# A change to a kernel

A Trainium2 kernel in raw Bass. Each change is traced through the code before it is run; then its result is given, and at the end why.

## The inputs

From the reference program:

~~~python
D_MODEL = 1024
BATCH = 1
SEQ = 256
DEPTH = 2
N_MIXERS = 2
RET_QK_DIM = 256
RET_HEADS = D_MODEL // RET_QK_DIM
RET_V_DIM = 2 * RET_QK_DIM
RET_QK = RET_HEADS * RET_QK_DIM
RET_V = RET_HEADS * RET_V_DIM
RET_CHUNK = 128
ROPE_BASE = 10000.0
DILATED_PAIRS = ((128, 1), (512, 4), (2048, 16))
ATT_GROUPS = 3
ATT_HEAD_DIM = 64
ATT_HEADS = D_MODEL // ATT_HEAD_DIM
ATT_GROUP_W = ATT_HEADS * ATT_HEAD_DIM
BAND_BLOCK = 128
NUM_BUCKETS = 32
MAX_DISTANCE = 2048
D_FF = ((8 * D_MODEL + 3 * 256 - 1) // (3 * 256)) * 256
DEEPNORM_ALPHA = (2 * DEPTH) ** 0.25
DEEPNORM_BETA = (8 * DEPTH) ** -0.25
LN_EPS = 1e-5
GN_EPS = 1e-5
GRID_W = 64
CTX_LEN = 256
N_EVEN = (DEPTH + 1) // 2
N_ODD = DEPTH // 2
C_HYENA = D_MODEL // 2
C_NA = D_MODEL - C_HYENA
NA_HEAD_DIM = 32
NA_HEADS = C_NA // NA_HEAD_DIM
NA_WIN_R = 8
NA_WIN_C = 16
NA_QB = 16
NA_BAND = NA_QB + NA_WIN_C
HYENA_ORDER = 2
HYENA_SHORT = 3
HYENA_EMB = 33
HYENA_BANDS = (HYENA_EMB - 1) // 2
HYENA_FILTER_HID = 64
def setup_inputs(seed=0):
    out = dict(first_inputs(seed))
    for name, value in second_inputs(seed + 1).items():
        if name != "x":
            out[name + "_2"] = value
    return out
def setup_inputs(seed=0):
    import zlib
    import numpy as np
    out = dict(_drawn_inputs(seed))
    spreads = {}
    factors = {'rel_bias': 2.976,
     'hy_f_b1_2': 2.698,
     'hy_f_b2_2': 2.713,
     'hy_f_freq_2': 8.0,
     'na_rpb_2': 2.863,
     'b_router_2': 2.837,
     'final_g_2': 8.535,
     'hy_short_b_2': 2.808}
    for name, (base, spread) in spreads.items():
        noise = np.random.default_rng([zlib.crc32(name.encode()), seed]).standard_normal(out[name].shape)
        drawn = base * np.exp(spread * noise) if base else spread * noise
        out[name] = __import__('jax').numpy.asarray(drawn.astype(out[name].dtype))
    for name, factor in factors.items():
        out[name] = (out[name] * factor).astype(out[name].dtype)
    return out
~~~

## The kernel

This version passes the check below. Parts that the changes do not touch are left out, as marked.

~~~python
from contextlib import ExitStack
import numpy as np
import concourse.bass as bass
from concourse import mybir
F32 = mybir.dt.float32
ALU = mybir.AluOpType
ACT = mybir.ActivationFunctionType
AX_X = mybir.AxisListType.X
P = 128
T = 256
TT = T // P
D = 1024
KD = D // P
RING = 3
# ... lines 15 to 18 left out
ITEMS = 12
SLOT = 2048
BANK = 512
# ... lines 22 to 32 left out
EXPERTS, FEXP = 8, 3584
# ... lines 34 to 57 left out
COL_AT = {}
_n = 0
for _name, _count in COLS:
    COL_AT[_name] = _n
    _n += _count
N_COLS = _n
class At:
    def __init__(self, i=None, e=None):
        self.i, self.e = i, e
    def plus(self, value, per_i, per_e=0):
        if self.i is not None:
            value = value + self.i * per_i
        if self.e is not None:
            value = value + self.e * per_e
        return value
HERE = At()
# ... lines 74 to 78 left out
        for name, count in stages:
            self.base[name] = total
            total += count
    def after(self, stage, k=0):
        return self.base[stage] + k + 1
def build(nc, a, out):
    ctx = ExitStack()
    with ctx:
# ... lines 87 to 105 left out
        cols = sb("cols", [P, N_COLS])
        silu_c = sb("silu_c", [P, KD, 2])
        mod = sb("mod", [P, 4, 16, 2])
        mod_a = sb("mod_a", [P, KD, 2])
        stat = sb("stat", [P, 64])
# ... lines 111 to 124 left out
        ps = ctx.enter_context(nc.psum_tensor("ps", [P, 8, BANK], F32))
        ident, rev, ones, tri, iota = (sq[:, i, :] for i in range(5))
        psf = ps[:, :, :].rearrange("p b n -> p (b n)")
        def carve(at, *shape):
            n = int(np.prod(shape))
            assert at + n <= BIG
            v = big[:, at:at + n]
            if len(shape) == 1:
                return v
            names = "abcd"[:len(shape)]
            kw = {k: s for k, s in zip(names[1:], shape[1:])}
            return v.rearrange(f"p ({' '.join(names)}) -> p {' '.join(names)}", **kw)
        def col(name, i, n=1):
            return cols[:, COL_AT[name] + i:COL_AT[name] + i + n]
        r_raw = carve(0, 8, 2, T)
        r_rot = carve(4096, 8, 2, T)
        r_v = carve(8192, TT, RH * RDV)
        r_gate = carve(12288, TT, RH * RDV)
        r_decay = carve(16384, RH, 384)
        r_rope = carve(17920, 2, T)
# ... lines 145 to 151 stand in the diff
        a_p = hid[:, 0:1152]
        a_pt = hid[:, 1152:2304]
        a_bias = carve(18432, 2, AG, T)
        b_hot = carve(0, 384)
# ... lines 156 to 184 left out
        m_acc = carve(0, TT, D)
        m_yc = carve(2048, D)
        m_sel = carve(3072, TT, P)
        m_selg = carve(3328, TT, P)
        m_selt = carve(3584, T)
        m_x = carve(4096, KD, P)
        m_raw = carve(12288, RING_E - RING, SLOT)
        def raw(s):
            return raw3[:, s, :] if s < RING else m_raw[:, s - RING, :]
        gates_dram = nc.dram_tensor("gate_rows", [1, 4 * D], F32, kind="Internal").ap()
        rows_dram = nc.dram_tensor("bias_rows", [AG * AH, ROWS_W], F32, kind="Internal").ap()
        landed = [sem(f"landed{s}") for s in range(RING_E)]
        ada_used = sem("ada_used")
        hi_ready = sem("hi_ready")
        split_ready = sem("split_ready")
        split_free = sem("split_free")
# ... lines 201 to 204 left out
        aux = {n: sem(f"in_{n}") for n in aux_names}
# ... lines 206 to 222 left out
        x_summed = Signal(sem("x_summed"), [(n, 2) for n in ("mix", "ffn2", "fourier", "moe")])
# ... lines 224 to 239 left out
        m_x_ready = sem("m_x_ready")
        m_x_scaled = sem("m_x_scaled")
        m_x_high = sem("m_x_high")
        m_x_cut = sem("m_x_cut")
        sel_turned = sem("sel_turned")
        yc_ready = sem("yc_ready")
        scattered = sem("scattered")
        shares_added = sem("shares_added")
        ada_ready = sem("ada_ready")
        ada_saved = sem("ada_saved")
# ... lines 250 to 265 left out
        selg_ready = sem("selg_ready")
# ... lines 267 to 271 left out
        def used(stage, n):
            return SPLIT + 2 * (FIRST_BLOCK[stage] + n - ADA) + 2
        block = ctx.enter_context(nc.Block())
        @block.sync
        def _(sp):
# ... lines 277 to 283 stand in the diff
                    sp.wait_ge(split_ready, 2 * (b - n - ADA))
                    if n == 0:
                        sp.wait_ge(x_ready.sem, x_ready.after("m2", 1))
                else:
                    sp.wait_ge(split_ready, at.plus(2 * (b - RING_E - ADA) + 2, 12, 84))
                k = src.shape[1]
                sp.dma_start(raw(SLOT_OF[b]).rearrange("p (k w) -> p k w", k=k), src
                             ).then_inc(landed[SLOT_OF[b]], 16)
            def wide(w, c0, half):
                return w.rearrange("(k p) n -> p k n", p=P)[:, 4 * half:4 * half + 4, bass.ds(c0, 512)]
            def narrow(w, c0):
                return w.rearrange("(k p) n -> p k n", p=P)[:, :, bass.ds(c0, 256)]
            def down(w, k0):
                return w.rearrange("(k p) n -> p k n", p=P)[:, bass.ds(k0, 2), :]
            def load_glu(stage, units, odd, gate, up, dn, at=HERE):
# ... lines 299 to 307 left out
                with sp.Fori(0, units - 2) as i:
                    here = At(i, at.e)
                    n = unit(i + 2, 10, here)
                    for half in range(2):
                        load(stage, n + half, dn((i + 1) * 2 + half), here)
                n = 10 + 6 * (units - 2)
                if odd:
                    load(stage, n, odd[0], at)
                    load(stage, n + 1, odd[1], at)
                    n += 2
                for half in range(2):
                    load(stage, n + half, dn(2 * (units - 1) + half), at)
                if odd:
                    load(stage, n + 2, odd[2], at)
            ada = a["w_ada_2"].rearrange("l (k p) n -> p (l k) n", p=P)
# ... lines 323 to 329 stand in the diff
                                     ).then_inc(landed[b % RING], 16)
            for b in range(8):
                load("ret_in", b, narrow(a["ret_w_in"], b * 256))
            for b in range(16):
# ... lines 334 to 336 left out
            def ffn(stage, layer):
                up = a["ffn_w_up"][layer, :, :]
                dn = a["ffn_w_down"][layer, :, :]
                load_glu(stage, 5, (narrow(up, 2560), narrow(up, FFN + 2560), down(dn, 20)),
                         lambda j, half: wide(up, j * 512, half), lambda j, half: wide(up, j * 512 + FFN, half),
# ... lines 342 to 372 left out
            sp.wait_ge(table_ready, 1)
            count = sp.value_load(table[0:1, ITEMS - 1:ITEMS], min_val=EXPERTS, max_val=ITEMS - 1)
# ... lines 375 to 377 left out
            for b in range(AHEAD):
                sp.wait_ge(split_ready, count * 84 + (2 * (FIRST_BLOCK["moe"] + b - RING_E - ADA) + 2))
                sp.dma_start(raw(b).rearrange("p (k w) -> p k w", k=4), w1[:, 0:4, 0:512]).then_inc(landed[b], 16)
            for t in range(TT):
                sp.wait_ge(x_ready.sem, x_ready.after("fin", t))
                sp.dma_start(out[t * P:(t + 1) * P, :], work[:, t, :]).then_inc(out_done, 16)
            sp.wait_ge(out_done, 16 * TT)
        @block.gpsimd
        def _(pool):
            pool.dma_start(sq[:, :, :], a["squares"]).then_inc(consts_in, 16)
            pool.dma_start(cols[:, :], a["cols"]).then_inc(consts_in, 16)
            pool.dma_start(x_tok[:, :, :], a["x"].rearrange("(t p) d -> p t d", p=P)).then_inc(x_in, 16)
            pool.dma_start(r_decay, a["decay"]).then_inc(aux["ret_consts"], 16)
            pool.dma_start(r_rope, a["rope"]).then_inc(aux["ret_consts"], 16)
            pool.dma_start(router_w[:, :, :], a["w_router_2"].rearrange("(k p) e -> p k e", p=P)
# ... lines 393 to 399 stand in the diff
                pool.dma_start(ln_gb[:, 0, :], gates_dram[0, hl * D:(hl + 1) * D].partition_broadcast(P)
                               ).then_inc(ln_in, 16)
                bias = a["b_ada_2"][hl // 2, (hl % 2) * 3072 + 2048:(hl % 2) * 3072 + 3072]
                pool.dma_start(ln_gb[:, 1, :], bias.partition_broadcast(P)).then_inc(ln_in, 16)
# ... lines 404 to 412 left out
            pool.dma_start(b_hot[0:BUCKETS, :], a["bucket_hot"]).then_inc(aux["bias_consts"], 16)
            pool.dma_start(b_tab[0:BUCKETS, :], a["rel_bias"]).then_inc(aux["bias_consts"], 16)
            pool.dma_start(b_mask[0:AG * AH, :], a["rel_mask"]).then_inc(aux["bias_consts"], 16)
            pool.wait_ge(rows_saved, 1)
            pool.dma_start(rows_dram, b_rows[0:AG * AH, :]).then_inc(aux["rows_out"], 16)
            load_ln(2)
            pool.wait_ge(aux["rows_out"], 16)
# ... lines 420 to 428 left out
            pool.dma_start(y_dft, a["dft"]).then_inc(aux["hyena_in"], 16)
            pool.dma_start(y_win, a["window"]).then_inc(aux["hyena_in"], 16)
            pool.dma_start(y_w3[0:HID, :, :], a["hy_f_w3_2"].rearrange("h (n c) -> h n c", n=4)
                           ).then_inc(aux["hyena_in"], 16)
            pool.dma_start(y_w12[0:EMB, 0, :], a["hy_f_w1_2"]).then_inc(aux["hyena_in"], 16)
            pool.dma_start(y_w12[0:HID, 1, :], a["hy_f_w2_2"]).then_inc(aux["hyena_in"], 16)
            pool.dma_start(y_feat[0:EMB, :], a["features"]).then_inc(aux["hyena_in"], 16)
            pool.wait_ge(hy_dve, 17)
            pool.dma_start(ctx_tok, a["ctx_2"].rearrange("(t p) d -> p t d", p=P)).then_inc(aux["ctx_in"], 16)
            pool.wait_ge(x_ready.sem, x_ready.after("mc", 1))
            pool.dma_start(n_mask, a["window_mask"]).then_inc(aux["n_mask"], 16)
            for h in range(NH):
# ... lines 441 to 447 left out
                if h == 0:
                    pool.wait_ge(aux["n_mask"], 16)
# ... lines 450 to 453 left out
            pool.dma_start(f_cs, a["fourier"]).then_inc(aux["fourier_in"], 16)
# ... lines 455 to 457 left out
            pool.wait_ge(x_summed.sem, x_summed.after("moe", 1))
            pool.dma_start(ln_gb[:, 0, :], a["final_g_2"].partition_broadcast(P)).then_inc(ln_in, 16)
        @block.tensor
        def _(pe):
            mm = nc.tensor.matmul
            def half_block(stage, n, half, at=HERE):
                m = 2 * (FIRST_BLOCK[stage] + n - ADA) + half
                pe.wait_ge(split_ready, at.plus(m + 1, 12, 84))
# ... lines 466 to 472 left out
            def x_tile(k, t):
                return x_hi[:, k, t * P:(t + 1) * P], x_lo[:, k, t * P:(t + 1) * P]
# ... lines 475 to 488 left out
            def project_wide(stage, n, g, tiles, free=True, at=HERE):
                base = PROJ_BASE[stage]
                for t in range(len(tiles)):
                    pe.wait_ge(proj_saved.sem, at.plus(base + g + t + 1, 6))
                for q in range(4):
# ... lines 494 to 499 left out
                    last.then_inc(split_free, 1)
            def accumulate(stage, n, lhs, k0, start, stop, at=HERE, tiles=TT):
                for k in range(2):
                    hi, lo = half_block(stage, n, k, at)
                    for t in range(tiles):
                        for half in range(2):
                            c = slice(half * 512, half * 512 + 512)
                            last = mm3(ps[:, 2 * t + half, :], lhs(k0 + k, t), (hi[:, c], lo[:, c]),
                                       start and k == 0, stop and k == 1)
# ... lines 509 to 515 stand in the diff
                    for q in (q0, q0 + 1):
                        hi, lo = (v.rearrange("p (k w) -> p k w", k=2) for v in half_block(stage, n, q % 2, at))
                        for t in range(tiles):
                            for k in range(2):
                                kk = 2 * q + k
                                last = mm3(ps[:, bank + t, :], lhs(kk, t), (hi[:, k, :], lo[:, k, :]),
                                           kk == 0, kk == KD - 1)
                        last.then_inc(split_free, 1)
                def turn(u, at, width=4):
                    pe.wait_ge(h_ready.sem, at.plus(h_ready.after(stage, u), 1, per_item))
# ... lines 526 to 530 left out
                def gate_free(u, at):
                    pe.wait_ge(silu_done.sem, at.plus(silu_done.after(stage, u) - 1, 1, per_item))
                def up_free(u, at):
                    pe.wait_ge(h_cut.sem, at.plus(h_cut.after(stage, u) - 1, 1, per_item))
                def downs(u, n, start, stop, at, count=2):
                    pe.wait_ge(h_cut.sem, at.plus(h_cut.after(stage, u), 1, per_item))
                    for b in range(count):
                        accumulate(stage, n + b, h_tile, 2 * b, start and b == 0, stop and b == count - 1, at, tiles)
                def unit(u, n, at, first=False):
                    gate_free(u, at)
                    columns(n, 0, 4, at)
                    if u:
                        turn(u - 1, at)
                    columns(n + 1, 2, 4, at)
                    up_free(u, at)
# ... lines 546 to 557 stand in the diff
                    downs(1, 14, False, False, here)
                n = 10 + 6 * (units - 2)
                if odd:
                    gate_free(units, at)
                    w = cut_block(stage, n, at)
                    for t in range(tiles):
                        for k in range(KD):
                            last = mm3(ps[:, 4 + t, 0:T], lhs(k, t), column_tile(w, k, slice(0, T)), k == 0, k == KD - 1)
                    last.then_inc(split_free, 2)
                    turn(units - 1, at)
                    up_free(units, at)
                    w = cut_block(stage, n + 1, at)
                    for t in range(tiles):
                        for k in range(KD):
                            last = mm3(ps[:, 6 + t, 0:T], lhs(k, t), column_tile(w, k, slice(0, T)), k == 0, k == KD - 1)
                    last.then_inc(split_free, 2)
                    downs(units - 1, n + 2, False, False, at)
                    turn(units, at, 2)
                    downs(units, n + 4, False, True, at, 1)
                else:
                    if before_last:
                        before_last()
                    turn(units - 1, at)
                    downs(units - 1, n, False, True, at)
# ... lines 582 to 606 stand in the diff
                g = PROJ_BASE["ret_in"] + b
                pe.wait_ge(proj_saved.sem, g + 1)
                for f in range(2):
                    for k in range(KD):
                        last = mm3(ps[:, 2 + g % 6, f * T:(f + 1) * T], column_tile(w, k, slice(f, 256, 2)), x_all(k),
                                   k == 0, k == KD - 1)
                last.then_inc(split_free, 2)
            tok_tiles = [lambda k, t=t: x_tile(k, t) for t in range(TT)]
            for nb in range(8):
                project_wide("ret_in", 8 + 2 * nb, 8 + 2 * nb, tok_tiles)
            pe.wait_ge(proj_saved.sem, proj_saved.after("ret_in", 23))
            for h in range(RH):
# ... lines 619 to 628 left out
                for t in range(TT):
                    bank = 1 + (2 * h + t) % 4
# ... lines 631 to 653 left out
            pe.wait_ge(aux["bias_consts"], 48)
# ... lines 655 to 661 left out
            with pe.Fori(0, 4) as i:
                for b in range(6):
# ... lines 664 to 669 left out
                    last.then_inc(split_free, 2)
# ... lines 671 to 730 left out
            pe.wait_ge(aux["hyena_in"], 96)
            mm(ps[0:HID, 0, 0:T], y_w12[0:EMB, 0, :], y_feat[0:EMB, :], start=True, stop=True).then_inc(hy_pe, 1)
            pe.wait_ge(hy_act, 1)
            mm(ps[0:HID, 1, 0:T], y_w12[0:HID, 1, :], y_arg[0:HID, 2, :], start=True, stop=True).then_inc(hy_pe, 1)
# ... lines 735 to 747 left out
            for o in range(2):
                pe.wait_ge(hy_dve, 13 + o)
                for part in range(2):
                    for f in range(2):
                        bank = 4 * (o % 2) + 2 * part + f
# ... lines 753 to 767 left out
            for b in range(10):
# ... lines 769 to 782 left out
                last.then_inc(split_free, 2)
# ... lines 784 to 841 left out
            pe.wait_ge(aux["fourier_in"], 16)
# ... lines 843 to 877 left out
            mm(ps[:, 4, 0:8], tri, m0, start=True, stop=True)
            mm(ps[:, 4, 8:16], ones, m0, start=True, stop=False)
            mm(ps[:, 4, 8:16], tri, m1, start=False, stop=True)
            mm(ps[:, 4, 16:24], ones, m0, start=True, stop=False)
            mm(ps[:, 4, 16:24], ones, m1, start=False, stop=True).then_inc(routed, 1)
            pe.wait_ge(table_ready, 1)
            count = pe.value_load(table[0:1, ITEMS - 1:ITEMS], min_val=EXPERTS, max_val=ITEMS - 1)
            def gather(nth):
                pe.wait_ge(sel_ready, nth)
                for k in range(KD):
                    for t in range(TT):
# ... lines 889 to 914 stand in the diff
            def link(ins):
                steps[0] += 1
                ins.then_inc(act_step, 1)
                act.wait_ge(act_step, steps[0])
            def ahead(stage, n, at=HERE):
                b = FIRST_BLOCK[stage] + n + AHEAD
                act.wait_ge(landed[SLOT_OF[b]],
                            at.plus(LANDING[b], 32 if b < FIRST_BLOCK["moe"] else 16, 112))
                for h in range(2):
                    m = 2 * (b - ADA) + h
                    act.wait_ge(split_free, at.plus(m + 1, 12, 84))
# ... lines 926 to 948 left out
            def glu(stage, units, odd, tiles, at=HERE, per_item=0):
                def high(u, at, width=4):
                    act.wait_ge(h_turned.sem, at.plus(h_turned.after(stage, u), 1, per_item))
                    src = psf[:, 6 * BANK:6 * BANK + width * tiles * P].rearrange("p (f t) -> p f t", f=width)
                    nc.scalar.activation(h_hi[:, 0:width, 0:tiles * P], src, ACT.Copy).then_inc(h_high.sem, 1)
                def silu(u, n, at, width=512):
                    act.wait_ge(split_free, at.plus(used(stage, n), 12, 84))
                    nc.scalar.activation(silu_sb[:, 0:tiles, 0:width], ps[:, 4:4 + tiles, 0:width], ACT.Silu
                                         ).then_inc(silu_done.sem, 1)
                def unit(u, n, at):
                    if u:
                        high(u - 1, at)
                    ahead(stage, n, at)
                    ahead(stage, n + 1, at)
                    silu(u, n + 1, at)
                    for b in range(2, 6 if u else 4):
                        ahead(stage, n + b, at)
                unit(0, 0, at)
                unit(1, 4, at)
                with act.Fori(0, units - 2) as i:
                    unit(2, 10, At(i, at.e))
                n = 10 + 6 * (units - 2)
                if odd:
                    high(units - 1, at)
                    silu(units, n, at, 256)
                    for b in range(4):
                        ahead(stage, n + b, at)
                    high(units, at, 2)
                else:
                    high(units - 1, at)
                    ahead(stage, n, at)
                    ahead(stage, n + 1, at)
# ... lines 981 to 986 left out
            act.wait_ge(aux["gates_out"], 16)
            g0 = PROJ_BASE["ret_in"]
            for b in range(8):
                ahead("ret_in", b)
                act.wait_ge(split_free, used("ret_in", b))
                nc.scalar.activation(r_raw[:, b, :, :].rearrange("p f t -> p (f t)"), ps[:, 2 + (g0 + b) % 6, :],
                                     ACT.Copy).then_inc(proj_saved.sem, 1)
            for nb in range(8):
                ahead("ret_in", 8 + 2 * nb)
                ahead("ret_in", 9 + 2 * nb)
                act.wait_ge(split_free, used("ret_in", 8 + 2 * nb + 1))
                for t in range(TT):
                    dst = (r_v if nb < 4 else r_gate)[:, t, (nb % 4) * BANK:(nb % 4 + 1) * BANK]
                    nc.scalar.activation(dst, ps[:, 2 + (g0 + 8 + 2 * nb + t) % 6, :],
                                         ACT.Copy if nb < 4 else ACT.Silu).then_inc(proj_saved.sem, 1)
# ... lines 1002 to 1019 left out
            act.wait_ge(aux["rows_out"], 16)
            for part in range(2):
                with act.Fori(0, 2) as i:
                    for b in range(6):
                        ahead("att_in", 12 * part + b, At(i))
                        act.wait_ge(split_free, used("att_in", 12 * part + b) + i * 12)
                        dst = (a_k if part else a_q).rearrange("p f t -> p (f t)")
                        nc.scalar.activation(dst[:, bass.ds(i * 3072 + b * BANK, BANK)], ps[:, 2 + (g0 + b) % 6, :],
                                             ACT.Copy, scale=1.0 if part else AHD ** -0.5).then_inc(proj_saved.sem, 1)
            v_flat = a_v.rearrange("p t n -> p (t n)")
            with act.Fori(0, 2) as i:
                for b in range(3):
                    ahead("att_in", 24 + 2 * b, At(i))
                    ahead("att_in", 25 + 2 * b, At(i))
                    act.wait_ge(split_free, used("att_in", 24 + 2 * b + 1) + i * 12)
# ... lines 1035 to 1071 left out
            def ctx_ready(t):
                act.wait_ge(aux["ctx_in"], 16)
# ... lines 1074 to 1079 left out
            for b in range(10):
                ahead("w_in", b)
                act.wait_ge(split_free, used("w_in", b))
# ... lines 1083 to 1094 left out
            act.wait_ge(split_free, used("w_in", 11))
            for t in range(4):
                nc.scalar.activation(n_v[:, t, :], ps[:, 2 + g % 6, :], ACT.Copy).then_inc(proj_saved.sem, 1)
                g += 1
            act.wait_ge(short_done, 12)
            for stage in ("vtok", "ytok"):
                if stage == "ytok":
                    act.wait_ge(conv_f, 1)
                for t in range(TT):
                    act.wait_ge(transposed.sem, transposed.after(stage, t))
                    nc.scalar.activation(z_u[:, t, :], ps[:, t, :], ACT.Copy).then_inc(tok_saved, 1)
            for c in range(4):
                act.wait_ge(conv_out, 4 + c + 1)
                nc.scalar.activation(x_hi[:, c, :], z[:, c, :], ACT.Copy).then_inc(fm_hi.sem, 1)
# ... lines 1109 to 1129 left out
            act.wait_ge(aux["router"], 32)
            nc.scalar.activation(router_hi[:, :, :], router_w[:, :, :], ACT.Copy).then_inc(router_cut, 1)
            act.wait_ge(route_var, 1)
            nc.scalar.activation(stat[:, 50:52], stat[:, 48:50], ACT.Exp).then_inc(route_exp, 1)
            def item_high(nth):
                act.wait_ge(m_x_ready, nth)
                nc.scalar.activation(x_hi[:, :, 0:P], m_x, ACT.Copy).then_inc(m_x_high, 1)
            act.wait_ge(table_ready, 1)
            count = act.value_load(table[0:1, ITEMS - 1:ITEMS], min_val=EXPERTS, max_val=ITEMS - 1)
            item_high(1)
# ... lines 1140 to 1151 stand in the diff
            V = nc.vector
            steps = [0]
            def link(ins):
                steps[0] += 1
                ins.then_inc(dve_step, 1)
                dve.wait_ge(dve_step, steps[0])
            V.memset(stat[:, 0:1], 0.0).then_inc(ada_used, 4)
# ... lines 1159 to 1165 stand in the diff
            V.memset(stat[:, 4:5], 0.0).then_inc(acc_read.sem, 4)
            def ahead(stage, n, at=HERE):
                b = FIRST_BLOCK[stage] + n + AHEAD
                for h in range(2):
                    m = 2 * (b - ADA) + h
                    dve.wait_ge(hi_ready, at.plus(m + 1, 12, 84))
                    V.tensor_tensor(w_lo[:, m % SPLIT, :], raw(SLOT_OF[b])[:, h * HALF:(h + 1) * HALF],
# ... lines 1173 to 1180 left out
            def layer_norm(stage, xs, n, acc):
                dve.wait_ge(split_free, acc)
                for t in range(TT):
                    for half in range(2):
                        c = slice(half * 512, half * 512 + 512)
                        V.scalar_tensor_tensor(work[:, t, c], x_tok[:, t, c], ALPHA, ps[:, 2 * t + half, :],
                                               ALU.mult, ALU.add).then_inc(acc_read.sem, 1)
# ... lines 1188 to 1195 left out
                for t in range(TT):
# ... lines 1197 to 1200 left out
                    V.scalar_tensor_tensor(x_tok[:, t, :], work[:, t, :], stat[:, 22 + t:23 + t], ln_gb[:, 1, :],
                                           ALU.mult, ALU.add).then_inc(x_ready.sem, 1)
                dve.wait_ge(x_ready.sem, x_ready.after(xs, 1))
            def rms_scale(stage, src, dst):
                for t in range(TT):
                    dve.wait_ge(squares.sem, squares.after(stage, t))
                    V.tensor_scalar(stat[:, 16 + t:17 + t], stat[:, 24 + t:25 + t], 1.0 / D, RMS_EPS, ALU.mult,
                                    ALU.add).then_inc(moments.sem, 1)
                for t in range(TT):
                    dve.wait_ge(roots.sem, roots.after(stage, t))
                    link(V.reciprocal(stat[:, 22 + t:23 + t], stat[:, 20 + t:21 + t]))
                    ins = V.tensor_scalar(dst[:, t, :], src[:, t, :], stat[:, 22 + t:23 + t], None, ALU.mult)
                    if stage == "fin":
                        link(ins)
                        ins = V.tensor_tensor(dst[:, t, :], dst[:, t, :], ln_gb[:, 0, :], ALU.mult)
                    ins.then_inc(x_ready.sem, 1)
            def modulate(stage, src, hl, which, hi, lo):
# ... lines 1218 to 1222 left out
                for q in range(4):
                    dve.wait_ge(transposed.sem, transposed.after(stage, q))
                    for c in (2 * q, 2 * q + 1):
                        ins = V.tensor_scalar(dst[:, c, :], ps[:, q, (c % 2) * T:(c % 2 + 1) * T],
                                              mod_a[:, c, 1:2], mod[:, hl, c, which:which + 1], ALU.mult, ALU.add)
                    ins.then_inc(modulated.sem, 1)
# ... lines 1229 to 1236 left out
            def residual(stage, xs, acc, hl):
                dve.wait_ge(split_free, acc)
                dve.wait_ge(ln_in, 32 * (5 + hl))
                link(V.tensor_tensor(ln_gb[:, 0, :], ln_gb[:, 0, :], ln_gb[:, 1, :], ALU.add))
                for t in range(TT):
                    for half in range(2):
                        c = slice(half * 512, half * 512 + 512)
                        V.tensor_tensor(work[:, t, c], ps[:, 2 * t + half, :], ln_gb[:, 0, c], ALU.mult
                                        ).then_inc(acc_read.sem, 1)
                for t in range(TT):
                    dve.wait_ge(acc_read.sem, acc_read.after(stage, 2 * t + 1))
# ... lines 1248 to 1254 stand in the diff
                    V.tensor_tensor(h_lo[:, 0:width, 0:tiles * P], src, h_hi[:, 0:width, 0:tiles * P].bitcast(F32),
                                    ALU.subtract).then_inc(h_cut.sem, 1)
                def hidden(u, n, at, width=512):
                    dve.wait_ge(split_free, at.plus(used(stage, n), 12, 84))
                    dve.wait_ge(silu_done.sem, at.plus(silu_done.after(stage, u), 1, per_item))
                    V.tensor_tensor(h_tok[:, 0:tiles, 0:width], silu_sb[:, 0:tiles, 0:width],
                                    ps[:, 6:6 + tiles, 0:width], ALU.mult).then_inc(h_ready.sem, 1)
                def unit(u, n, at):
                    if u:
                        low(u - 1, at)
                    for b in range(4):
                        ahead(stage, n + b, at)
                    hidden(u, n + 3, at)
                    if u:
# ... lines 1269 to 1274 stand in the diff
                with dve.Fori(0, units - 2) as i:
                    unit(2, 10, At(i, at.e))
                n = 10 + 6 * (units - 2)
                if odd:
                    low(units - 1, at)
                    ahead(stage, n, at)
                    ahead(stage, n + 1, at)
                    hidden(units, n + 1, at, 256)
                    ahead(stage, n + 2, at)
                    ahead(stage, n + 3, at)
                    low(units, at, 2)
                else:
                    low(units - 1, at)
# ... lines 1288 to 1306 stand in the diff
            dve.wait_ge(aux["ret_consts"], 32)
            cos, sin = r_rope[:, 0, :], r_rope[:, 1, :]
            for b in range(8):
                ahead("ret_in", b)
# ... lines 1311 to 1325 left out
            def group_norm(u):
                h, t = u // 2, u % 2
                bank = 1 + u % 4
# ... lines 1329 to 1406 left out
            dve.wait_ge(aux["hyena_in"], 96)
# ... lines 1408 to 1433 left out
            for o in range(2):
                dve.wait_ge(hy_pe, 13 + o)
                for part in range(2):
                    for f in range(2):
                        ins = V.tensor_tensor(y_k[:, o, part, f, :], ps[:, 4 * (o % 2) + 2 * part + f, :],
                                              y_rn[:, o, :], ALU.mult)
                ins.then_inc(hy_dve, 1)
# ... lines 1441 to 1444 left out
            for c in range(12):
# ... lines 1446 to 1452 left out
                V.scalar_tensor_tensor(z[:, c, 0:T - 1], z_raw[:, c, 1:T], wc[2], z[:, c, 0:T - 1],
                                       ALU.mult, ALU.add).then_inc(short_done, 1)
# ... lines 1455 to 1458 left out
            for o in range(2):
# ... lines 1460 to 1470 left out
                V.tensor_tensor(v_im, v_im, w_flat[:, D:2 * D], ALU.add).then_inc(conv_y, 1)
# ... lines 1472 to 1512 left out
            for e in range(1, EXPERTS):
                ins = V.memset(pairs[:, 1, e, 0:e], 1.0)
            link(ins)
            for t in range(TT):
# ... lines 1517 to 1530 left out
                ins = V.tensor_tensor(stat[:, 48 + t:49 + t], stat[:, 53:54], stat[:, 52:53], ALU.subtract)
                if t == 0:
                    link(ins)
            ins.then_inc(route_var, 1)
# ... lines 1535 to 1538 left out
            for t in range(TT):
                link(V.tensor_scalar(gates[:, t, :], route[:, t, 2, :], stat[:, 56 + t:57 + t], None, ALU.mult))
                ins = V.scalar_tensor_tensor(gates[:, t, :], route[:, t, 3, :], stat[:, 58 + t:59 + t], gates[:, t, :],
# ... lines 1542 to 1545 left out
            for t in range(TT):
                ins = V.tensor_tensor(route[:, t, 1, :], route[:, t, 2, :], route[:, t, 3, :], ALU.add)
            ins.then_inc(ranked, 1)
# ... lines 1549 to 1562 left out
            for r in range(ITEMS - 1 - EXPERTS):
# ... lines 1564 to 1568 left out
                for t in range(TT):
                    link(V.tensor_scalar(over[:, 2, :], item_pos[:, t, 0:EXPERTS], -float(P), None, ALU.add))
# ... lines 1571 to 1573 left out
                    link(V.reduce_sum(item_gate[:, t, q:q + 1], over[:, 2, :], AX_X))
            link(V.reduce_sum(table_f[:, ITEMS - 1:ITEMS], counts, AX_X))
            link(V.tensor_scalar(table_f[:, ITEMS - 1:ITEMS], table_f[:, ITEMS - 1:ITEMS], float(EXPERTS), None,
                                 ALU.add))
# ... lines 1578 to 1583 stand in the diff
            def select(at_item):
                for t in range(TT):
                    ins = V.tensor_scalar(m_sel[:, t, :], iota, pos_flat[:, bass.ds(at_item + t * ITEMS, 1)], None,
                                          ALU.is_equal)
                ins.then_inc(sel_ready, 1)
            def select_weighted(at_item):
                for t in range(TT):
                    ins = V.tensor_scalar(m_selg[:, t, :], iota, pos_flat[:, bass.ds(at_item + t * ITEMS, 1)],
                                          gate_flat[:, bass.ds(at_item + t * ITEMS, 1)], ALU.is_equal, ALU.mult)
                ins.then_inc(selg_ready, 1)
            def item_input(nth):
                dve.wait_ge(gathered, nth)
                a_bc = mod_a[:, :, 1:2].broadcast_to([P, KD, P])
                b_bc = mod[:, 3, 0:8, 0:1].broadcast_to([P, KD, P])
                V.tensor_tensor(m_x, psf[:, 2 * BANK:4 * BANK].rearrange("p (k s) -> p k s", k=KD), a_bc, ALU.mult
# ... lines 1599 to 1625 stand in the diff
            for t in range(TT):
                link(V.tensor_tensor(m_acc[:, t, :], m_acc[:, t, :], ln_gb[:, 0, :], ALU.mult))
                V.tensor_tensor(x_tok[:, t, :], x_tok[:, t, :], m_acc[:, t, :], ALU.add).then_inc(x_summed.sem, 1)
            dve.wait_ge(x_summed.sem, x_summed.after("moe", 1))
# ... lines 1630 to 1677 left out
def kernel(**inputs):
# ... lines 1679 to 1712 left out
    ins = {n: nc.dram_tensor(f"in_{n}", v.shape, _mybir.dt.float32, kind="ExternalInput").ap()
# ... lines 1714 to 1718 left out
~~~

## The check

Each version is built for the chip and then run in the instruction-level simulator with its race detector on. The run must end, and the outputs must be finite and agree with the reference within bounds. A version can fail by a data race, a semaphore race, a deadlock, NaN or inf, wrong values, a read of memory that it has not written, or a refusal by the build. The simulator fills memory that was never written with NaN and refuses most reads of bytes that still belong to an earlier tile. The race detector takes semaphore waits and drains, with what follows from them, as order. Queue order serves between TensorE's matmuls and transposes, except in the row-tile case below; on another engine it does not order a compute instruction's write after an earlier compute instruction's read, whatever the distance. It also counts as data races, when nothing orders them, two engines on one PSUM bank and 32-partition quadrant, reads included; two matmuls from different row tiles of one tiling mode into one bank and quadrant; and two Pool instructions in which different Q7 cores both read or both write the same 16 partitions, the cores being counted from each operand's start partition. A wait on an engine's compute instruction covers its earlier compute instructions. Most reads of SBUF or PSUM bytes last written under another tensor's name are refused, padding included.

## Change 1, to the kernel above

~~~diff
--- before.py
+++ after.py
@@ -145,7 +145,7 @@
         r_st = carve(18432, 2, 384)
         r_tmp = carve(19200, 2, T)
         r_y = carve(0, TT, RH * RDV)
-        ada_rows = carve(0, 4 * D)
+        ada_rows = carve(0, 4, 3 * D)
         a_q = carve(0, 24, T)
         a_k = carve(6144, 24, T)
         a_v = carve(12288, TT, AG * D)
@@ -277,7 +277,7 @@
             def load(stage, n, src, at=HERE):
                 b = FIRST_BLOCK[stage] + n
                 if b < ADA + RING:
-                    sp.wait_ge(ada_used, 4 + 2 * ((b - RING) // 2 + 1))
+                    sp.wait_ge(ada_used, 4 + b - RING + 1)
                 elif b < FIRST_BLOCK["moe"]:
                     sp.wait_ge(split_ready, at.plus(2 * (b - RING - ADA) + 2, 12))
                 elif n < RING_E and at.e is None:
@@ -323,7 +323,7 @@
             for layer in range(2):
                 with sp.Fori(0, 2) as i:
                     for b in range(12):
-                        sp.wait_ge(ada_used, 4 + 24 * layer + 2 * ((b - RING) // 2 + 1) + i * 12)
+                        sp.wait_ge(ada_used, 4 + 24 * layer + b - RING + 1 + i * 12)
                         k0 = layer * 8 + 4 * (b % 2)
                         sp.dma_start(raw(b % RING).rearrange("p (k w) -> p k w", k=4),
                                      ada[:, k0:k0 + 4, bass.ds(i * 3072 + (b // 2) * 512, 512)]
@@ -393,7 +393,8 @@
                            ).then_inc(aux["router"], 16)
             pool.dma_start(router_b[:, :], a["b_router_2"].partition_broadcast(P)).then_inc(aux["router"], 16)
             pool.wait_ge(ada_saved, 30)
-            pool.dma_start(gates_dram, ada_rows[0:1, :]).then_inc(aux["gates_out"], 16)
+            pool.dma_start(gates_dram.rearrange("o (l d) -> o l d", l=4), ada_rows[0:1, :, 2 * D:3 * D]
+                           ).then_inc(aux["gates_out"], 16)
             pool.wait_ge(aux["gates_out"], 16)
             def load_gate(hl, used_by):
                 pool.wait_ge(*used_by)
@@ -509,7 +510,8 @@
                     last.then_inc(split_free, 1)
             def wait_acc(stage):
                 pe.wait_ge(acc_read.sem, acc_read.base[stage])
-            def glu(stage, units, odd, tiles, lhs, at=HERE, per_item=0, before_last=None):
+            def glu(stage, units, odd, tiles, lhs, at=HERE, per_item=0, after_first=None, after_down=None,
+                    before_last=None):
                 def h_tile(k, t):
                     return h_hi[:, k, t * P:(t + 1) * P], h_lo[:, k, t * P:(t + 1) * P]
                 def columns(n, q0, bank, at):
@@ -546,12 +548,16 @@
                     columns(n + 2, 0, 6, at)
                     columns(n + 3, 2, 6, at)
                 unit(0, 0, at)
+                if after_first:
+                    after_first()
                 unit(1, 4, at)
                 if per_item:
                     pe.wait_ge(yc_ready, at.plus(1, 0, 1))
                 else:
                     wait_acc(stage)
                 downs(0, 8, True, False, at)
+                if after_down:
+                    after_down()
                 with pe.Fori(0, units - 2) as i:
                     here = At(i, at.e)
                     unit(2, 10, here)
@@ -582,25 +588,23 @@
             pe.wait_ge(ada_ready, 1)
             with pe.Fori(0, 4) as i:
                 for nb in range(6):
-                    w = []
+                    pe.wait_ge(ada_saved, nb + 1 + i * 6)
                     for b in (2 * nb, 2 * nb + 1):
                         pe.wait_ge(landed[b % RING], LANDING[b] + i * 64)
-                        w.append(raw(b % RING).rearrange("p (k w) -> p k w", k=4))
-                    pe.wait_ge(ada_saved, nb + 1 + i * 6)
-                    if nb < 4:
-                        for f in range(4):
-                            for k in range(KD):
-                                last = mm(ps[:, nb, 2 * f:2 * f + 2], w[k // 4][:, k % 4, f * P:(f + 1) * P],
-                                          silu_c[:, k, :], start=k == 0, stop=k == KD - 1)
-                        last.then_inc(ada_used, 2)
-                    else:
-                        for k in range(KD):
-                            last = mm(ps[0:1, nb, :], silu_c[:, k, 0:1], w[k // 4][:, k % 4, :],
-                                      start=k == 0, stop=k == KD - 1)
-                        last.then_inc(ada_used, 2)
+                        w = raw(b % RING).rearrange("p (k w) -> p k w", k=4)
+                        for k in range(4):
+                            last = mm(ps[0:2, nb, :], silu_c[:, 4 * (b % 2) + k, :], w[:, k, :],
+                                      start=b % 2 == 0 and k == 0, stop=b % 2 == 1 and k == 3)
+                        last.then_inc(ada_used, 1)
+            pe.wait_ge(ada_saved, 30)
+            for hl in range(4):
+                for f in range(16):
+                    last = nc.tensor.transpose(ps[:, 6, hl * 32 + 2 * f:hl * 32 + 2 * f + 2],
+                                               ada_rows[0:2, hl, f * P:(f + 1) * P], ident[0:2, 0:2])
+            last.then_inc(ada_used, 1)
             pe.wait_ge(x_in, 16)
-            pe.wait_ge(ada_saved, 30)
             transposes("x0", x_tok, KD)
+            pe.wait_ge(ada_saved, 31)
             pe.wait_ge(fm_saved.sem, fm_saved.after("x0", 3))
             for b in range(8):
                 w = cut_block("ret_in", b)
@@ -889,26 +893,29 @@
                         last = mm(psf[:, 2 * BANK + k * P:2 * BANK + (k + 1) * P], work[:, t, k * P:(k + 1) * P],
                                   m_sel[:, t, :], start=t == 0, stop=t == TT - 1)
                 last.then_inc(gathered, 1)
+            def scatter(nth):
+                pe.wait_ge(yc_ready, nth + 1)
+                for t in range(TT):
+                    for half in range(2):
+                        bank = (2, 3, 5, 7)[2 * t + half]
+                        last = mm(ps[:, bank, :], m_selt[:, t * P:(t + 1) * P], m_yc[:, half * 512:half * 512 + 512],
+                                  start=True, stop=True)
+                    last.then_inc(scattered, 1)
             gather(1)
             with pe.Fori(0, count) as e:
                 at = At(None, e)
                 def next_rows():
-                    pe.wait_ge(shares_added, e * 2 + 1)
+                    pe.wait_ge(shares_added, e * 2 + 3)
                     gather(e + 2)
+                def turn_selection():
+                    pe.wait_ge(selg_ready, e + 1)
+                    for t in range(TT):
+                        last = nc.tensor.transpose(ps[:, 7, t * P:(t + 1) * P], m_selg[:, t, :], ident)
+                    last.then_inc(sel_turned, 1)
                 pe.wait_ge(m_x_cut, e + 1)
-                glu("moe", 7, None, 1, lambda k, t: x_tile(k, 0), at, per_item=7, before_last=next_rows)
-                pe.wait_ge(selg_ready, e + 1)
-                for t in range(TT):
-                    last = nc.tensor.transpose(ps[:, 4, t * P:(t + 1) * P], m_selg[:, t, :], ident)
-                last.then_inc(sel_turned, 1)
-                pe.wait_ge(yc_ready, e + 2)
-                pe.wait_ge(m_x_ready, e + 2)
-                for t in range(TT):
-                    for half in range(2):
-                        bank = (5, 7, 2, 3)[2 * t + half]
-                        last = mm(ps[:, bank, :], m_selt[:, t * P:(t + 1) * P], m_yc[:, half * 512:half * 512 + 512],
-                                  start=True, stop=True)
-                    last.then_inc(scattered, 1)
+                glu("moe", 7, None, 1, lambda k, t: x_tile(k, 0), at, per_item=7, after_first=lambda: scatter(e),
+                    after_down=next_rows, before_last=turn_selection)
+            scatter(count)
         @block.scalar
         def _(act):
             steps = [0]
@@ -1140,12 +1147,13 @@
             with act.Fori(0, count) as e:
                 at = At(None, e)
                 glu("moe", 7, False, 1, at, per_item=7)
+                act.wait_ge(split_free, at.plus(used("moe", 37), 0, 84))
                 item_high(e + 2)
                 act.wait_ge(split_free, at.plus(used("moe", 41), 0, 84))
-                act.wait_ge(shares_added, e * 2 + 1)
+                act.wait_ge(shares_added, e * 2 + 3)
                 nc.scalar.activation(m_yc, ps[:, 0:2, :].rearrange("p b n -> p (b n)"), ACT.Copy)
                 act.wait_ge(sel_turned, e + 1)
-                nc.scalar.activation(m_selt, ps[:, 4, 0:T], ACT.Copy).then_inc(yc_ready, 1)
+                nc.scalar.activation(m_selt, ps[:, 7, 0:T], ACT.Copy).then_inc(yc_ready, 1)
             rms("fin", x_tok, x_of("moe", 0))
         @block.vector
         def _(dve):
@@ -1159,7 +1167,6 @@
             V.memset(stat[:, 5:6], 0.0).then_inc(split_free, SPLIT)
             V.memset(stat[:, 6:7], 0.0).then_inc(silu_done.sem, 1)
             V.memset(stat[:, 7:8], 0.0).then_inc(h_cut.sem, 1)
-            V.memset(stat[:, 8:9], 0.0).then_inc(yc_ready, 1)
             V.memset(stat[:, 9:10], 0.0).then_inc(shares_added, 1)
             V.memset(stat[:, 1:2], 0.0).then_inc(ada_saved, 6)
             V.memset(stat[:, 2:3], 0.0).then_inc(proj_saved.sem, 6)
@@ -1248,7 +1255,7 @@
                     V.tensor_tensor(x_tok[:, t, :], x_tok[:, t, :], work[:, t, :], ALU.add
                                     ).then_inc(x_summed.sem, 1)
                 dve.wait_ge(x_summed.sem, x_summed.after(xs, 1))
-            def glu(stage, units, odd, tiles, at=HERE, per_item=0, between=None):
+            def glu(stage, units, odd, tiles, at=HERE, per_item=0, after_first=None, between=None):
                 def low(u, at, width=4):
                     dve.wait_ge(h_high.sem, at.plus(h_high.after(stage, u), 1, per_item))
                     src = psf[:, 6 * BANK:6 * BANK + width * tiles * P].rearrange("p (f t) -> p f t", f=width)
@@ -1269,6 +1276,8 @@
                         ahead(stage, n + 4, at)
                         ahead(stage, n + 5, at)
                 unit(0, 0, at)
+                if after_first:
+                    after_first()
                 unit(1, 4, at)
                 if between:
                     between()
@@ -1288,19 +1297,17 @@
                     ahead(stage, n, at)
                     ahead(stage, n + 1, at)
             dve.wait_ge(consts_in, 32)
-            mod_flat = mod[:, :, :, :].rearrange("p l f c -> p (l f) c")
+            rows_flat = ada_rows.rearrange("p l n -> p (l n)")
             with dve.Fori(0, 4) as i:
                 for nb in range(6):
                     dve.wait_ge(ada_used, 4 + 2 * nb + 2 + i * 12)
-                    if nb < 4:
-                        V.tensor_tensor(mod_flat[:, bass.ds(i * 16 + nb * 4, 4), :],
-                                        ps[:, nb, 0:8].rearrange("p (f c) -> p f c", c=2),
-                                        cols[:, bass.ds(i * 24 + COL_AT["b_ada"] + nb * 4, 4)].unsqueeze(2)
-                                        .broadcast_to([P, 4, 2]), ALU.add).then_inc(ada_saved, 1)
-                    else:
-                        V.tensor_copy(ada_rows[0:1, bass.ds(i * D + (nb - 4) * BANK, BANK)], ps[0:1, nb, :]
-                                      ).then_inc(ada_saved, 1)
-            dve.wait_ge(ada_saved, 30)
+                    V.tensor_copy(rows_flat[0:2, bass.ds(i * 3 * D + nb * BANK, BANK)], ps[0:2, nb, :]
+                                  ).then_inc(ada_saved, 1)
+            b_ada = cols[:, COL_AT["b_ada"]:COL_AT["b_ada"] + 96].rearrange("p (l f) -> p l f", l=4)
+            dve.wait_ge(ada_used, 4 + 48 + 1)
+            V.tensor_tensor(mod[:, :, :, :], ps[:, 6, 0:128].rearrange("p (l f c) -> p l f c", l=4, f=16),
+                            b_ada[:, :, 0:16].unsqueeze(3).broadcast_to([P, 4, 16, 2]), ALU.add).then_inc(ada_saved, 1)
+            dve.wait_ge(ada_saved, 31)
             for b in range(AHEAD):
                 ahead("ret_in", b - AHEAD)
             save_fm("x0", 4)
@@ -1578,6 +1585,8 @@
             V.tensor_copy(table[:, :], table_f[:, :]).then_inc(table_ready, 1)
             dve.wait_ge(table_ready, 1)
             link(V.memset(m_acc, 0.0))
+            link(V.memset(m_yc, 0.0))
+            V.memset(m_selt, 0.0).then_inc(yc_ready, 1)
             count = dve.value_load(table[0:1, ITEMS - 1:ITEMS], min_val=EXPERTS, max_val=ITEMS - 1)
             pos_flat = item_pos[:, :, :].rearrange("p t e -> p (t e)")
             gate_flat = item_gate[:, :, :].rearrange("p t e -> p (t e)")
@@ -1599,27 +1608,32 @@
                                 ).then_inc(m_x_scaled, 1)
                 dve.wait_ge(m_x_scaled, nth)
                 V.tensor_tensor(m_x, m_x, b_bc, ALU.add).then_inc(m_x_ready, 1)
+            def item_low(nth):
                 dve.wait_ge(m_x_high, nth)
                 dve.wait_ge(m_x_ready, nth)
                 V.tensor_tensor(x_lo[:, :, 0:P], m_x, x_hi[:, :, 0:P].bitcast(F32), ALU.subtract
                                 ).then_inc(m_x_cut, 1)
+            def add_shares(nth):
+                for t in range(TT):
+                    dve.wait_ge(scattered, nth * 2 + (t + 1))
+                    dve.wait_ge(shares_added, nth * 2 + 1)
+                    for half in range(2):
+                        c = slice(half * BANK, half * BANK + BANK)
+                        ins = V.tensor_tensor(m_acc[:, t, c], m_acc[:, t, c], ps[:, (2, 3, 5, 7)[2 * t + half], :],
+                                              ALU.add)
+                    ins.then_inc(shares_added, 1)
             select(0)
             item_input(1)
+            item_low(1)
             with dve.Fori(0, count) as e:
                 def between():
                     dve.wait_ge(m_x_cut, e + 1)
                     select_weighted(e)
                     select(e + 1)
-                glu("moe", 7, False, 1, At(None, e), per_item=7, between=between)
-                item_input(e + 2)
-                for t in range(TT):
-                    dve.wait_ge(scattered, e * 2 + t + 1)
-                    dve.wait_ge(shares_added, e * 2 + 1)
-                    share = psf[:, 5 * BANK:8 * BANK].rearrange("p (b n) -> p b n", b=3)[:, 0:3:2, :] if t == 0 \
-                        else ps[:, 2:4, :]
-                    V.tensor_tensor(m_acc[:, t, :].rearrange("p (b n) -> p b n", b=2),
-                                    m_acc[:, t, :].rearrange("p (b n) -> p b n", b=2), share, ALU.add
-                                    ).then_inc(shares_added, 1)
+                    item_input(e + 2)
+                glu("moe", 7, False, 1, At(None, e), per_item=7, after_first=lambda: add_shares(e), between=between)
+                item_low(e + 2)
+            add_shares(count)
             link(V.memset(stat[:, 0:1], 0.0))
             dve.wait_ge(ln_in, 32 * 8)
             link(V.tensor_tensor(ln_gb[:, 0, :], ln_gb[:, 0, :], ln_gb[:, 1, :], ALU.add))
~~~

### Trace

1. Hunks in order.
 - `ada_rows` becomes `carve(0, 4, 3 * D)`, 12288 words of `big`.
 - `load` and the ada load loop count `ada_used` per block instead of per pair.
 - The gates DMA reads `ada_rows[0:1, :, 2D:3D]`.
 - PE `glu` gains `after_first` and `after_down`.
 - The PE ada matmuls write `ps[0:2, nb, :]`; 64 transposes fill bank 6; `ada_saved` 31 is waited for after the x0 transposes.
 - `scatter` moves after unit 0 of the next item, on banks 2, 3, 5, 7; the selection transposes move to bank 7.
 - ACT: `item_high` waits on block 37, the `shares_added` target grows by 2, and `m_selt` comes from bank 7.
 - DVE: the early `yc_ready` memset goes and memsets of `m_yc` and `m_selt` come; ada copies plus one `mod` op; `item_low` and `add_shares` split out; `item_input(e + 2)` goes into `between`.

2. Does `ada_used` protect the ring? It starts at 4 and PE adds 1 per block. The load of global block g waits for 4 + g − 3 + 1. For g = 0 that is 2, already met; for g = 3 it is 5, so block 0 is used; for g = 47 it is 49, so block 44 is used. In `load`, b = 48..50 wait for 50..52, which are blocks 45..47 (48 blocks, as 4 trips of 12). PE cannot add before the initial 4, because its blocks land only after SP's first waits. `landed` still grows by 64 per trip (4 loads of 16 per slot). The counts agree.

3. Ada accumulation. For nb, block 2nb starts at k = 0 and block 2nb+1 stops at k = 3, over `silu_c[:, 0..7, :]`, into two partitions by 512 fp32, one bank. DVE waits for 4 + 2nb + 2 + 12i, both blocks. PE waits `ada_saved` nb + 1 + 6i, starting from 6: at i = 1, nb = 0 that is 7, the first copy. Bank reuse is ordered.

4. Could the larger `ada_rows` hit another user of `big`? It ends at 12288. The early DMAs go to `r_decay` at 16384 and `r_rope` at 17920. `r_raw` (0..4096) and `r_v` (8192..12288) are written by ACT after `aux["gates_out"]` 16, so after the DMA's read, and after `split_free` of ret_in blocks, which PE issues after its transposes. `r_rot` comes from what ACT saves. No overlap in time.

5. The gates DMA. `ada_saved` 30 is 6 + 24 copies, so all rows are there. Source and destination are both [1, 4, 1024]; row 0 is the old `silu_c[:, k, 0:1]` product. The strides stay within one partition.

6. The ada transposes. Input [2, 128], identity [2, 2], output [128, 2], fp32. Is `ident` loaded? PE waits `ada_saved` 30, and DVE's copies follow `consts_in` 32, so yes. All start at row 0, hence no mixed row tiles. Each overwrites its own two columns; clearing bits elsewhere in the bank harms nothing, since the Trainium skill's PSUM page says `first_mm` clears bits and not data. DVE waits for 4 + 48 + 1 = 53, the last transpose.

7. The `mod` operation. Column hl*32 + 2f + c matches `(l f c)`; f is the chunk of 128 columns, equal to the old nb*4 + f. `b_ada` is 4 by 24, cut to 16, with a zero step over c: three free dimensions, against three 3-D patterns for tensor_tensor. One PSUM input and one SBUF input is legal. Bank 6 is read while PE runs the x0 transposes; `modulate` shows transposes in banks 0..3, and PE waits for 31 before ret_in touches 2..7. DVE waits for 31 itself before proceeding.

8. Is the first scatter reading unwritten memory? DVE zeroes `m_yc`, then `m_selt` with `yc_ready` +1, and `scatter(0)` waits for 1. Zero is added to `m_acc`. ACT's trip e raises `yc_ready` to e + 2, and `scatter(e)` waits e + 1. The removed early increment had only the moe waits as consumers in the printed code.

9. Banks under scatter. With tiles = 1, gates use bank 4, ups and turned h bank 6, downs 0 and 1. Banks 2 and 3 hold `gather(e + 1)`; `item_input(e + 1)` has read them before `m_x_cut` e + 1, which PE awaits before the trip. After the loop, `scatter(count)` has no such wait. Its `yc_ready` count + 1 comes from ACT after `item_high(count + 1)`, which waited `m_x_ready` count + 1, so the read is over. Bank 7: `turn_selection` follows PE's wait on `shares_added` 2e + 3, so both shares were read; the next scatter waits for ACT's copy through `yc_ready`.

10. Shares. From 1, `add_shares(e)` makes 2e + 2 and 2e + 3. At e = 0 PE's wait is 3; at e = 5 it is 13. `m_acc` is reread after 2e + 1, which is all earlier shares. ACT overwrites `m_yc` and `m_selt` only after 2e + 3, which follows both scatters. That closes reuse of those buffers.

11. Is there a cycle? DVE in `between` does `select(e + 1)`, then waits `gathered` e + 2. PE reaches `gather(e + 2)` after downs of blocks 8 and 9. These need `low(0)`, run in DVE's unit 1, and DVE's `ahead` calls through n = 7, all before `between`. PE's wait on shares is met by `add_shares(e)` before unit 1, whose scatter needs only the prior item's `yc_ready`. ACT needs nothing from `between` until `item_high(e + 2)` or `high` of later units, which PE can turn only later. No cycle.

12. Overwriting x and the selections. Units are 0..6; trip i = 4 uses columns 34..37, downs 38 and 39, and then 40 and 41. So `used("moe", 37)` plus 84e covers the last x read, and `item_low` follows `m_x_high`. `m_x` is rewritten after `m_x_cut` e + 1, which covers both readers. `m_selg` is the risky one: block 37 does not cover the later `turn_selection(e − 1)`. But `add_shares(e)` waits for `scattered` 2e + 2 before `between`, and `scatter(e)` follows those transposes on PE; closed. `m_sel` is rewritten after `gathered` e + 1.

13. Weighing. Left-out lines (`transposes`, `save_fm`, the scratch of `rms`) are not judged. The riskiest new access is the `m_selg` rewrite, closed by `dve.wait_ge(scattered, nth * 2 + (t + 1))`; the three-free-dimension `mod` op is the other place of small doubt. The forecast is a pass.

Verdict before the run: it passes the check (chance of passing: 83 in 100).

### Result

The version passed the check.

## Why change 1 passed

A near version failed with a data race:

~~~text
PsumBankConflict: PSUM bank conflict (core 0): PE WRITE(ps) and the earlier Activation READ(ps) both use PSUM bank 4, partitions 0-31, and nothing orders them: the earlier instruction is Activation instruction #779 and engine PE is only synchronized with Activation instructions through #777.
Prior Instruction I-10194 : ACT Activation wait:S[sel_turned]>=R[Activation_tmp_10191] out=[dt.float32@big_set+3584:[[20032, 128], [1, 256]]] in=[dt.float32@ps_set+2048:[[4096, 128], [1, 256]], 0, 1, 0] func=ActivationFunctionType.Copy  update:S[yc_ready]++1
[cut]
~~~

From that version to this one:

~~~diff
--- before.py
+++ after.py
@@ -898,5 +898,5 @@
                 for t in range(TT):
                     for half in range(2):
-                        bank = (5, 7, 2, 3)[2 * t + half]
+                        bank = (2, 3, 5, 7)[2 * t + half]
                         last = mm(ps[:, bank, :], m_selt[:, t * P:(t + 1) * P], m_yc[:, half * 512:half * 512 + 512],
                                   start=True, stop=True)
@@ -1154,5 +1154,5 @@
                 nc.scalar.activation(m_yc, ps[:, 0:2, :].rearrange("p b n -> p (b n)"), ACT.Copy)
                 act.wait_ge(sel_turned, e + 1)
-                nc.scalar.activation(m_selt, ps[:, 4, 0:T], ACT.Copy).then_inc(yc_ready, 1)
+                nc.scalar.activation(m_selt, ps[:, 7, 0:T], ACT.Copy).then_inc(yc_ready, 1)
             rms("fin", x_tok, x_of("moe", 0))
         @block.vector
@@ -1618,9 +1618,9 @@
                     dve.wait_ge(scattered, nth * 2 + (t + 1))
                     dve.wait_ge(shares_added, nth * 2 + 1)
-                    share = psf[:, 5 * BANK:8 * BANK].rearrange("p (b n) -> p b n", b=3)[:, 0:3:2, :] if t == 0 \
-                        else ps[:, 2:4, :]
-                    V.tensor_tensor(m_acc[:, t, :].rearrange("p (b n) -> p b n", b=2),
-                                    m_acc[:, t, :].rearrange("p (b n) -> p b n", b=2), share, ALU.add
-                                    ).then_inc(shares_added, 1)
+                    for half in range(2):
+                        c = slice(half * BANK, half * BANK + BANK)
+                        ins = V.tensor_tensor(m_acc[:, t, c], m_acc[:, t, c], ps[:, (2, 3, 5, 7)[2 * t + half], :],
+                                              ALU.add)
+                    ins.then_inc(shares_added, 1)
             select(0)
             item_input(1)
~~~

Most easily broken: the turned selection's bank across the item boundary. With `tiles` 1, the next item's gates write bank 4 in unit 0, now ahead of `scatter(e)` and its `pe.wait_ge(yc_ready, nth + 1)`. Up and turned h stay in bank 6. Bank 7 is next written by that scatter, whose wait covers `nc.scalar.activation(m_selt, ps[:, 7, 0:T], ACT.Copy).then_inc(yc_ready, 1)`.

The near version's ACT read `ps[:, 4, 0:T]` there, though the transposes already wrote bank 7. The message's read, `ps_set+2048`, is 4 × 512 words, bank 4; it is instruction #779, the one that raises `yc_ready`. PE was ordered only through #777, likely `item_high(e + 2)`, reached through `m_x_cut`; the two ACT copies come after it. The PE write is not named, likely a gate matmul of the next item's unit 0.

The kernel before the change also used bank 4, but PE waited `yc_ready` e + 2 in the same trip, before any next gate. The deciding rule, that two engines on one bank and quadrant need an order, is in the message; the Trainium skill's PSUM page states it too, as a hardware error.

The trace in hindsight. The forecast was right. Step 9 decided it: gates in bank 4, the selection in bank 7, and "the next scatter waits for ACT's copy through `yc_ready`". The recounts hold: 49 for block 47, 50..52 for blocks 48..50, 53 after the transposes, 30 and 31 for `ada_saved`, `shares_added` 3 and 13, blocks 34..37 in the last loop trip. Step 13 ranked `m_selg` as riskiest; the near run broke at the selection's bank instead. Steps 4 and 7 lean partly on left-out lines, for `r_rot` and for the x0 transposes' banks. The pass settles, for the simulator, the doubt about the three-free-dimension `mod` operand and those two places.

To carry over. When a consumer's wait moves past the next iteration's first matmuls, check that the PSUM bank another engine still reads is not one those matmuls write, and that reader and writer name the same bank.
